# A change to a kernel

A Trainium2 kernel in Tile. Each change is traced through the code before it is run; then its result is given, and at the end why.

## The inputs

From the reference program:

~~~python
D_MODEL = 2048
BATCH = 1
SEQ = 512
DEPTH = 2
NORM_EPS = 1e-6
BLOCK = 128
LRU_WIDTH = 1024
LRU_BLOCKS = 8
LRU_BLOCK_DIM = LRU_WIDTH // LRU_BLOCKS
CONV_WIDTH = 4
LRU_C = 8.0
SWA_Q_HEADS = 16
SWA_KV_HEADS = 2
SWA_HEAD_DIM = 64
SWA_GROUP = SWA_Q_HEADS // SWA_KV_HEADS
SWA_WIDTH = SWA_Q_HEADS * SWA_HEAD_DIM
SWA_KV_WIDTH = SWA_KV_HEADS * SWA_HEAD_DIM
WINDOW = 128
EVEN_SPLITS = [LRU_WIDTH, LRU_WIDTH, SWA_WIDTH, SWA_KV_WIDTH, SWA_KV_WIDTH, SWA_WIDTH]
EVEN_IN = sum(EVEN_SPLITS)
EVEN_MIX = LRU_WIDTH + SWA_WIDTH
MLA_HEADS = 8
MLA_Q_RANK = 768
MLA_KV_RANK = 512
MLA_NOPE = 128
MLA_ROPE = 64
MLA_V = 128
MLA_WIDTH = MLA_HEADS * MLA_V
ROPE_THETA = 10000.0
DIFF_HEADS = 8
DIFF_QK = 64
DIFF_V = 2 * DIFF_QK
DIFF_QK_WIDTH = DIFF_HEADS * 2 * DIFF_QK
DIFF_WIDTH = DIFF_HEADS * DIFF_V
DIFF_LAYER_IDX = 1
DIFF_LAMBDA_INIT = 0.8 - 0.6 * math.exp(-0.3 * DIFF_LAYER_IDX)
ODD_IN = sum(ODD_SPLITS)
ODD_MIX = MLA_WIDTH + DIFF_WIDTH
~~~

The reference program's inputs, by name, type and shape:

~~~text
x: float32 [1, 512, 2048]
norm_gains: float32 [2, 2048]
final_norm_gain: float32 [2048]
l0_w_in: float32 [2048, 4352]
l0_conv_w: float32 [4, 1024]
l0_conv_b: float32 [1024]
l0_gate_x_w: float32 [8, 128, 128]
l0_gate_x_b: float32 [8, 128]
l0_gate_a_w: float32 [8, 128, 128]
l0_gate_a_b: float32 [8, 128]
l0_lru_lambda: float32 [1024]
l0_sinks: float32 [16]
l0_w_out: float32 [2048, 2048]
l1_w_in: float32 [2048, 6464]
l1_q_norm: float32 [768]
l1_w_uq: float32 [768, 1536]
l1_kv_norm: float32 [512]
l1_w_ukv: float32 [512, 2048]
l1_lambda_q1: float32 [64]
l1_lambda_k1: float32 [64]
l1_lambda_q2: float32 [64]
l1_lambda_k2: float32 [64]
l1_subln: float32 [128]
l1_w_out: float32 [2048, 2048]
~~~

## The kernel

This version passes the check below.

~~~python
import math
from contextlib import ExitStack
import numpy as np
import concourse.bass as bass
from concourse import mybir
from concourse._compat import with_exitstack
F32 = mybir.dt.float32
F32R = mybir.dt.float32r
AF = mybir.ActivationFunctionType
ALU = mybir.AluOpType
AX = mybir.AxisListType
P = 128
S = 512
D = 2048
KT = D // P
NB = S // P
EPS = 1e-6
NEG = -1e30
LAMBDA_INIT = 0.8 - 0.6 * math.exp(-0.3)
NSLOT = 76
DEBUG = False
MANUAL = {mybir.EngineType.PE, mybir.EngineType.Activation, mybir.EngineType.DVE}
C_G0, C_G1, C_GF = 0, 16, 32
C_CW = 48
C_CB = C_CW + 32
C_GXB = C_CB + 8
C_GAB = C_GXB + 8
C_LAM = C_GAB + 8
C_SINK = C_LAM + 8
C_QN = C_SINK + 16
C_KVN = C_QN + 6
C_SUB = C_KVN + 4
C_SGN = C_SUB + 1
C_DL = C_SGN + 1
NSM = C_DL + 256
class Interleave:
    def __init__(self):
        self.now = 0.0
        self.tasks = []
        self.n = 0
        self.busy = False
        self.forced = 0.0
        self.pace = 1.0
    def spawn(self, gen, delay=0.0):
        self.n += 1
        self.tasks.append((self.now + delay, self.n, gen))
    def _run(self, task):
        self.tasks.remove(task)
        try:
            d = next(task[2])
        except StopIteration:
            return
        self.tasks.append((self.now + d * self.pace, task[1], task[2]))
    def tick(self):
        if self.busy:
            return
        self.busy = True
        while True:
            ready = [t for t in self.tasks if t[0] <= self.now]
            if not ready:
                break
            self._run(min(ready, key=lambda t: t[:2]))
        self.busy = False
    def until(self, cond):
        while not cond():
            t = min(self.tasks, key=lambda t: t[:2])
            if t[0] > self.now:
                self.forced += t[0] - self.now
                self.now = t[0]
            self._run(t)
@with_exitstack
def trunk_kernel(ctx: ExitStack, tc, xT, w0, w0o, wg, w1, wuq, wuk, wuv, w1o, small, cst, outT):
    nc = tc.nc
    pe, act, dve, pool = nc.tensor, nc.scalar, nc.vector, nc.gpsimd
    cp = ctx.enter_context(tc.tile_pool(name="const", bufs=1))
    wp = ctx.enter_context(tc.tile_pool(name="wts", bufs=3))
    gp = ctx.enter_context(tc.tile_pool(name="gatew", bufs=2))
    bp = ctx.enter_context(tc.tile_pool(name="work", bufs=NSLOT))
    tp = ctx.enter_context(tc.tile_pool(name="tiny", bufs=24))
    ps = ctx.enter_context(tc.tile_pool(name="psum", bufs=2, space=bass.MemoryType.PSUM))
    E = mybir.EngineType
    if MANUAL:
        ctx.enter_context(tc.manual_schedule(engines=MANUAL))
    dp = ctx.enter_context(tc.tile_pool(name="scratch", bufs=1, space=bass.MemoryType.DRAM))
    il = Interleave()
    cnt = [0]
    def nm(s):
        cnt[0] += 1
        return f"{s}_{cnt[0]}"
    def wk(name, dt=F32):
        return bp.tile([P, S], dt, name=nm(name), tag="w")
    def tiny(n, name="t"):
        return tp.tile([P, n], F32, name=nm(name), tag="tiny")
    def bank(tag, name):
        return ps.tile([P, S], F32, name=nm(name), tag=tag, bufs=2)
    def mm(out, lhsT, rhs, start, stop):
        n = 1
        for d in rhs.shape[1:]:
            n *= d
        if rhs.dtype == F32R:
            il.now += n * 0.42e-3 if n >= 256 else 0.213
        else:
            il.now += n * 1.67e-3 + 0.005
        pe.matmul(out, lhsT, rhs, start=start, stop=stop, skip_group_check=True)
    def transpose(out, in_):
        il.now += 0.142
        pe.transpose(out, in_, ident)
    def high(dst, src):
        act.activation(dst, src, AF.Copy)
    def low(dst, src, h):
        dve.tensor_tensor(dst, src, h.bitcast(F32), ALU.subtract)
    def split(src, gain=None):
        h = wk("sh", F32R)
        l = wk("sl", F32R)
        if gain is None:
            high(h, src)
            low(l, src, h)
        else:
            act.activation(h, src, AF.Identity, scale=gain)
            dve.scalar_tensor_tensor(l, src, gain, h.bitcast(F32), ALU.mult, ALU.subtract)
        return h, l
    def mm3(out, wh, wl, x, start, stop):
        mm(out, wh, x[0], start, False)
        mm(out, wh, x[1], False, False)
        mm(out, wl, x[0], False, stop)
    pieces = []
    state = {"dma": 0, "split": 0}
    class Piece:
        def __init__(self, src, n, kept=False):
            self.src, self.n, self.kept = src, n, kept
            self.i = len(pieces)
            pieces.append(self)
        def load(self):
            self.raw = wp.tile([P, 1024], F32, name=nm("wr"), tag="wr")
            nc.sync.dma_start(self.raw[:, : self.n], self.src)
        def split(self):
            n = self.n
            if self.kept:
                self.parts = [split(self.raw[:, i : i + S]) for i in range(0, n, S)]
            else:
                h = wp.tile([P, 1024], F32R, name=nm("wh"), tag="wh")
                high(h[:, :n], self.raw[:, :n])
                l = wp.tile([P, 1024], F32R, name=nm("wl"), tag="wl")
                low(l[:, :n], self.raw[:, :n], h[:, :n])
                self.parts = [(h[:, i : i + S], l[:, i : i + S]) for i in range(0, n, S)]
            self.raw = None
        def ready(self):
            last = len(pieces) - 1
            while state["split"] <= min(self.i + 1, last):
                while state["dma"] <= min(state["split"] + 2, last):
                    pieces[state["dma"]].load()
                    state["dma"] += 1
                pieces[state["split"]].split()
                state["split"] += 1
        def get(self, off, n):
            h, l = self.parts[off // S]
            return h[:, off % S : off % S + n], l[:, off % S : off % S + n]
    jobs = []
    class Job:
        def __init__(self, parts, X, done, pre=None, norm=None, tag="mm", block=None, half=None):
            self.parts, self.X, self.done, self.pre, self.norm = parts, X, done, pre, norm
            self.tag, self.block, self.half = tag, block, half
            self.acc = None
            jobs.append(self)
        def step(self, j):
            pc, off, k = self.parts[j]
            pc.ready()
            il.until(lambda: self.X[k] is not None)
            x = self.X[k]
            out = self.acc
            start, stop = j == 0, j == len(self.parts) - 1
            if self.block is None:
                wh, wl = pc.get(off, P)
                if self.half is not None:
                    c = slice(256 * self.half, 256 * self.half + 256)
                    out, x = out[:, c], (x[0][:, c], x[1][:, c])
                mm3(out, wh, wl, x, start, stop)
            else:
                c = slice(self.block * P, (self.block + 1) * P)
                mm3(out, x[0][:, c], x[1][:, c], pc.get(off, S), start, stop)
            il.tick()
        def begin(self):
            if self.pre:
                self.pre()
            if self.acc is None:
                self.acc = bank(self.tag, "acc")
        def end(self):
            acc = self.acc
            if self.norm is None or self.norm.r is not None:
                self.done(acc)
            else:
                def wait():
                    while self.norm.r is None:
                        yield 0.5
                    self.done(acc)
                il.spawn(wait())
            il.tick()
        def run(self):
            self.begin()
            for j in range(len(self.parts)):
                self.step(j)
            self.end()
    def run_pair(a, b, n):
        m = len(a.parts) - n
        for j in (a, b):
            j.begin()
            for i in range(m):
                j.step(i)
        for j in (a, b):
            for i in range(m, m + n):
                j.step(i)
            j.end()
    def big_parts(wt, m, kept=False):
        parts = []
        for hf in range(2):
            pc = Piece(wt[m, hf], 1024, kept)
            parts += [(pc, j * P, hf * 8 + j) for j in range(8)]
        return parts
    def big_job(wt, m, X, done, pre=None, norm=None):
        return Job(big_parts(wt, m), X, done, pre, norm)
    def column_rstd(parts, n, rc, cols=None):
        cols = cols or range(NB)
        t = bank("pt", "rc")
        k = len(cols)
        for i, c in enumerate(cols):
            for j, s in enumerate(parts):
                mm(t[:, i : i + 1], s[:, c * P : (c + 1) * P], ones[:, 0:1], j == 0, j == len(parts) - 1)
        dve.tensor_scalar(rc, t[:, :k], 1.0 / n, EPS, ALU.mult, ALU.add)
        pool.tensor_tensor(rc, rc, nhalf[:, 0:1].to_broadcast([P, k]), ALU.pow)
    def broadcast(rc, k, out):
        rh = tp.tile([P, k], F32R, name=nm("rh"), tag="tinyr")
        rl = tp.tile([P, k], F32R, name=nm("rl"), tag="tinyr")
        dve.tensor_copy(rh, rc)
        low(rl, rc, rh)
        t = bank("pt", "rb")[:, : k * P]
        dgs = []
        for r in (rh, rl):
            dg = wk("dg", F32R)[:, : k * P]
            dve.tensor_tensor(dg.rearrange("p (b q) -> p b q", b=k),
                              ident.unsqueeze(1).to_broadcast([P, k, P]),
                              r.bitcast(F32).unsqueeze(2).to_broadcast([P, k, P]), ALU.mult)
            dgs.append(dg)
        yield 1.5
        mm(t, onesr, dgs[0], True, False)
        mm(t, onesr, dgs[1], False, True)
        out.append(t)
    class Norm:
        def __init__(self, n):
            self.acc, self.n, self.r = None, n, None
        def add(self, src):
            if self.acc is None:
                self.acc = wk("ss")
                act.activation(self.acc, src, AF.Square)
            else:
                sq = wk("sq")
                act.activation(sq, src, AF.Square)
                dve.tensor_tensor(self.acc, self.acc, sq, ALU.add)
        def finish(self):
            out = []
            self.col = cp.tile([P, NB], F32, name=nm("rcol"))
            column_rstd([self.acc], self.n, self.col)
            yield 2.0
            yield from broadcast(self.col, NB, out)
            yield 0.8
            r = wk("rstd")
            act.activation(r, out[0], AF.Copy)
            self.r = r
            self.acc = None
    sm = cp.tile([P, NSM], F32, name="sm")
    cc = cp.tile([P, 2 * P + 2 * P + S + 2 * S], F32, name="cc")
    ident = cc[:, 0:P]
    ones = cc[:, P : 2 * P]
    smask = cc[:, 2 * P : 4 * P]
    cmask = cc[:, 4 * P : 4 * P + S]
    cosT = cc[:, 4 * P + S : 4 * P + 2 * S]
    sinT = cc[:, 4 * P + 2 * S : 4 * P + 3 * S]
    nhalf = cp.tile([P, 1], F32, name="nhalf")
    pool.memset(nhalf, -0.5)
    onesr = cp.tile([P, P], F32R, name="onesr")
    g0 = cp.tile([P, KT], F32, name="g0")
    def col(c):
        return sm[:, c : c + 1]
    X0 = [None] * KT
    n0 = Norm(D)
    first = [bank("o", "acck"), bank("o", "accv")]
    W = {}
    def first_weights(m, q):
        raw = wk("fr")
        nc.sync.dma_start(raw, w0[m, q // 2][:, (q % 2) * S : (q % 2 + 1) * S])
        return raw
    pool.dma_start(g0, small[:, C_G0 : C_G0 + KT])
    xin = [None] * KT
    raws = {}
    def load_x(k):
        xin[k] = wk("xin")
        nc.sync.dma_start(xin[k], xT[k])
    raws[0, 0] = first_weights(0, 0)
    load_x(0)
    raws[1, 0] = first_weights(1, 0)
    for k in range(1, KT):
        if k % 4 == 3 and k < KT - 1:
            for m in range(2):
                raws[m, k // 4 + 1] = first_weights(m, k // 4 + 1)
        load_x(k)
    nc.sync.dma_start(sm, small)
    nc.sync.dma_start(cc, cst)
    def early(k):
        n0.add(xin[k])
        xin[k] = None
    for k in range(KT):
        if k % 4 == 0:
            W[0] = split(raws.pop((0, k // 4)))
        if k == 0:
            X0[k] = split(xin[k], g0[:, k : k + 1])
        if k % 4 == 0:
            W[1] = split(raws.pop((1, k // 4)))
        if k:
            X0[k] = split(xin[k], g0[:, k : k + 1])
        c = slice((k % 4) * P, (k % 4 + 1) * P)
        for m in range(2):
            mm3(first[m], W[m][0][:, c], W[m][1][:, c], X0[k], k == 0, k == KT - 1)
        if k >= 4 and k % 2 == 0:
            early(k // 2 - 2)
    W.clear()
    def first_norm():
        high(onesr, ones)
        for k in range(KT):
            if xin[k] is not None:
                n0.add(xin[k])
                xin[k] = None
                yield 0.75
        yield 1.0
        yield from keys_values()
    sp4 = cp.tile([P, 8], F32, name="sp4")
    nsink = cp.tile([P, 16], F32, name="nsink")
    lam = cp.tile([P, 1], F32, name="lam")
    subs = cp.tile([P, 1], F32, name="subs")
    def parameters():
        lam8 = sm[:, C_LAM : C_LAM + 8]
        na = tiny(8)
        dve.tensor_scalar(na, lam8, -1.0, None, ALU.mult)
        ab = tiny(8)
        dve.tensor_tensor(ab, na, lam8, ALU.max)
        ey = tiny(8)
        act.activation(ey, ab, AF.Exp, scale=-1.0)
        s1 = tiny(8)
        dve.tensor_scalar(s1, ey, 2.0, None, ALU.add)
        s2 = tiny(8)
        dve.reciprocal(s2, s1)
        sr = tiny(8)
        dve.tensor_tensor(sr, ey, s2, ALU.mult)
        sq2 = tiny(8)
        dve.tensor_tensor(sq2, sr, sr, ALU.mult)
        hp = tiny(8)
        dve.tensor_scalar(hp, sq2, 1.0 / 19.0, 1.0 / 17.0, ALU.mult, ALU.add)
        for j in (15, 13, 11, 9, 7, 5, 3, 1):
            dve.tensor_tensor(hp, hp, sq2, ALU.mult)
            dve.tensor_scalar(hp, hp, 1.0 / j, None, ALU.add)
        dve.tensor_tensor(hp, hp, sr, ALU.mult)
        relu = tiny(8)
        dve.tensor_scalar(relu, na, 0.0, None, ALU.max)
        dve.scalar_tensor_tensor(sp4, hp, 2.0, relu, ALU.mult, ALU.add)
        dve.tensor_scalar(sp4, sp4, 4.0, None, ALU.mult)
        dve.tensor_scalar(nsink, sm[:, C_SINK : C_SINK + 16], -1.0, None, ALU.mult)
        dl = cp.tile([P, 64], F32, name="dl")
        lame = []
        for j in range(2):
            acc = tiny(1)
            c = C_DL + 128 * j
            dve.tensor_tensor_reduce(dl, sm[:, c : c + 64], sm[:, c + 64 : c + 128], 1.0, 0.0, ALU.mult, ALU.add, acc)
            e = tiny(1)
            act.activation(e, acc, AF.Exp)
            lame.append(e)
        dve.scalar_tensor_tensor(lam, lame[0], LAMBDA_INIT, lame[1], ALU.add, ALU.subtract)
        dve.tensor_scalar(subs, col(C_SUB), 1.0 - LAMBDA_INIT, None, ALU.mult)
        yield 0
    def evac(acc, norm, name):
        assert norm.r is not None
        z = wk(name)
        dve.tensor_tensor(z, acc, norm.r, ALU.mult)
        return z
    def stacks(z):
        a, b = wk("qa", F32R), wk("qb", F32R)
        high(a[0:64], z[0:64])
        high(b[64:128], z[64:128])
        low(a[64:128], z[0:64], a[0:64])
        low(b[0:64], z[64:128], b[64:128])
        return a, b
    def stacked_scores(out, q, hh, qs, kh, kl, ks):
        r = slice(64 * hh, 64 * hh + 64)
        mm(out, q[:, qs], kh[:, ks], True, False)
        mm(out, q[r, qs], kl[r, ks], False, True)
    kh, kl, vs = [None] * 2, [None] * 2, [None] * 2
    def keys_values():
        yield from n0.finish()
        kz = evac(first[0], n0, "kz")
        vz = evac(first[1], n0, "vz")
        first.clear()
        yield 1.5
        t = bank("pt", "vt")
        for n in range(NB):
            transpose(t[:, n * P : (n + 1) * P], vz[:, n * P : (n + 1) * P])
        for g in range(2):
            r, q = slice(64 * g, 64 * g + 64), slice(64 - 64 * g, 128 - 64 * g)
            kh[g], kl[g] = wk("kh", F32R), wk("kl", F32R)
            high(kh[g][r], kz[r])
            high(kh[g][q], kz[r])
            low(kl[g][r], kz[r], kh[g][r])
            low(kl[g][q], kz[r], kh[g][r])
        yield 1.0
        t3 = t.rearrange("p (n f) -> p n f", n=NB)
        for g in range(2):
            v = wk("vs", F32R)
            v3 = v.rearrange("p (n f) -> p n f", n=NB)
            f = slice(64 * g, 64 * g + 64)
            high(v3[:, :, 0:64], t3[:, :, f])
            low(v3[:, :, 64:128], t3[:, :, f], v3[:, :, 0:64])
            vs[g] = v
    Y0 = [None] * 16
    hs, os_, zg = {}, {}, {}
    def lru(t, xp, gw):
        xc = wk("xc")
        cw = [col(C_CW + 8 * j + t) for j in range(4)]
        dve.tensor_scalar(xc, xp[:, 0:S], cw[0], col(C_CB + t), ALU.mult, ALU.add)
        for j in range(1, 4):
            dve.scalar_tensor_tensor(xc, xp[:, j : j + S], cw[j], xc, ALU.mult, ALU.add)
        yield 4.0
        gi, th = wk("gi"), wk("th")
        xs = split(xc)
        gh = gp.tile([P, 2 * P], F32R, name=nm("gh"), tag="gh", bufs=1)
        gl = gp.tile([P, 2 * P], F32R, name=nm("gl"), tag="gl", bufs=1)
        high(gh, gw)
        low(gl, gw, gh)
        yield 3.0
        for j, (dst, b) in enumerate(((gi, C_GXB), (th, C_GAB))):
            a = bank("sc", "ga")
            mm3(a, gh[:, j * P : (j + 1) * P], gl[:, j * P : (j + 1) * P], xs, True, True)
            act.activation(dst, a, AF.Sigmoid, bias=col(b + t))
        yield 2.0
        act.activation(th, th, AF.Tanh, scale=sp4[:, t : t + 1])
        dve.scalar_tensor_tensor(gi, gi, 2.0, xc, ALU.mult, ALU.mult)
        yield 1.0
        rec = wk("rec")
        dve.tensor_scalar(rec, th, 1.0, None, ALU.add)
        dve.reciprocal(rec, rec)
        sq = wk("sqt")
        act.activation(sq, th, AF.Sqrt)
        yield 3.0
        dve.tensor_tensor(sq, sq, rec, ALU.mult)
        dve.tensor_scalar(rec, rec, 2.0, -1.0, ALU.mult, ALU.add)
        dve.tensor_tensor(gi, gi, sq, ALU.mult)
        h = wk("h")
        dve.tensor_tensor_scan(h, rec, gi, 0.0, ALU.mult, ALU.add)
        hs[t] = h
    def swa(t, z):
        g = t // 4
        q = stacks(z)
        yield 3.5
        negm, den, prs = [], [], []
        for hh in range(2):
            negm.append(tiny(4, "negm"))
            den.append(tiny(4, "den"))
            prs.append([None, None])
        for half in range(2):
            for hh in range(2):
                hd = 2 * t + hh
                sc = bank("sc", "sc").rearrange("p (a b) -> p a b", a=2)
                pr = wk("pr").rearrange("p (a b) -> p a b", a=2)
                prs[hh][half] = pr
                for i in range(2):
                    n = 2 * half + i
                    k0 = max(n - 1, 0) * P
                    stacked_scores(sc[:, i], q[hh], hh, slice(n * P, (n + 1) * P), kh[g], kl[g], slice(k0, k0 + 2 * P))
                for i in range(2):
                    n = 2 * half + i
                    w, mk = (P, smask[:, P:]) if n == 0 else (2 * P, smask)
                    c = slice(n, n + 1)
                    dve.tensor_tensor_reduce(pr[:, i, :w], sc[:, i, :w], mk, -0.125, nsink[:, hd : hd + 1],
                                             ALU.add, ALU.min, negm[hh][:, c])
                    act.activation(pr[:, i, :w], pr[:, i, :w], AF.Exp, scale=-1.0,
                                   bias=negm[hh][:, c], accum_out=den[hh][:, c])
                yield 1.2
        for hh in range(2):
            es = tiny(4, "es")
            act.activation(es, negm[hh], AF.Exp, bias=col(C_SINK + 2 * t + hh))
            dve.tensor_tensor(den[hh], den[hh], es, ALU.add)
            dve.reciprocal(den[hh], den[hh])
            for n in range(NB):
                w = P if n == 0 else 2 * P
                pr = prs[hh][n // 2]
                dve.tensor_scalar(pr[:, n % 2, :w], pr[:, n % 2, :w], den[hh][:, n : n + 1], None, ALU.mult)
        yield 3.0
        def block(hh, n, cur):
            o = P if cur and n else 0
            return prs[hh][n // 2][:, n % 2, o : o + P]
        o0, o1 = bank("o", "o0"), bank("o", "o1")
        q0, q1 = (o.rearrange("p (h b q) -> p h b q", h=2, b=2) for o in (o0, o1))
        groups = [
            (0, [(0, 0, 1), (0, 1, 0), (1, 0, 1), (1, 1, 0)], [(o0, 0, S, True)]),
            (2, [(0, 2, 1), (0, 3, 0), (1, 2, 1), (1, 3, 0)], [(o1, 0, S, True)]),
            (1, [(0, 1, 1), (1, 1, 1), (0, 2, 0), (1, 2, 0)], [(q0[:, :, 1], 0, 256, False), (q1[:, :, 0], 256, 256, False)]),
            (3, [(0, 3, 1), (1, 3, 1)], [(q1[:, :, 1], 0, 256, False)]),
        ]
        pend = None
        def attend(j, ph, pl, outs):
            st = vs[g][:, j * P : (j + 1) * P]
            for o, c, n, first_ in outs:
                mm(o, st, ph[:, c : c + n], first_, False)
                mm(o, st, pl[:, c : c + n], False, True)
        for j, blks, outs in groups:
            pt = bank("pt", "pt")
            for i, b in enumerate(blks):
                transpose(pt[:, i * P : (i + 1) * P], block(*b))
            w = len(blks) * P
            ph, pl = wk("ph", F32R), wk("pl", F32R)
            high(ph[:, :w], pt[:, :w])
            low(pl[:, :w], pt[:, :w], ph[:, :w])
            yield 1.5
            if pend:
                attend(*pend)
            pend = (j, ph, pl, outs)
        yield 1.0
        attend(*pend)
        yield 1.0
        r = wk("so")
        A, B = slice(0, 64), slice(64, 128)
        for i, o in enumerate((o0, o1)):
            c = slice(256 * i, 256 * i + 256)
            act.activation(r[A, c], o[B, 0:256], AF.Copy)
            act.activation(r[B, c], o[A, 256:512], AF.Copy)
        yield 1.5
        for i, o in enumerate((o0, o1)):
            c = slice(256 * i, 256 * i + 256)
            dve.tensor_tensor(r[A, c], r[A, c], o[A, 0:256], ALU.add)
            dve.tensor_tensor(r[B, c], r[B, c], o[B, 256:512], ALU.add)
        os_[t] = r
    def gates0(t, za, zb):
        while t not in hs or t not in os_:
            yield 1.0
        act.activation(za, za, AF.Silu)
        act.activation(zb, zb, AF.Silu)
        yield 1.8
        dve.tensor_tensor(za, hs.pop(t), za, ALU.mult)
        dve.tensor_tensor(zb, os_.pop(t), zb, ALU.mult)
        Y0[2 * t] = za
        Y0[2 * t + 1] = zb
    def layer0_jobs(t):
        def x_done(acc):
            xp = gp.tile([P, S + 4], F32, name=nm("xp"), tag="xp", bufs=1)
            dve.memset(xp[:, 0:3], 0.0)
            dve.tensor_tensor(xp[:, 3 : 3 + S], acc, n0.r, ALU.mult)
            gw = gp.tile([P, 2 * P], F32, name=nm("gw"), tag="gw")
            pool.dma_start(gw, wg[t])
            il.spawn(lru(t, xp, gw), 0.5)
        def q_done(acc):
            il.spawn(swa(t, evac(acc, n0, "qz")), 1.0)
        zs = []
        def g_done(acc):
            zs.append(evac(acc, n0, "gz"))
            if len(zs) == 2:
                il.spawn(gates0(t, *zs), 1.0)
        big_job(w0, 2 + 4 * t, X0, x_done, None, n0)
        big_job(w0, 4 + 4 * t, X0, q_done, None, n0)
        big_job(w0, 3 + 4 * t, X0, g_done, None, n0)
        big_job(w0, 5 + 4 * t, X0, g_done, None, n0)
    il.spawn(first_norm())
    il.spawn(parameters(), 14.0)
    for t in range(8):
        layer0_jobs(t)
    class Output:
        def __init__(self, wt, Y, res, sink, count):
            self.Y, self.YS, self.res, self.xr = Y, [None] * 16, res, {}
            self.next = 0
            self.jobs = [big_job(wt, m, self.YS, self.done(m, sink), self.pre(m)) for m in range(count)]
        def split_next(self):
            k = self.next
            self.YS[k] = split(self.Y[k])
            self.Y[k] = None
            self.next += 1
        def splitter(self, upto, gap):
            while self.next < upto:
                while self.Y[self.next] is None:
                    yield 0.5
                self.split_next()
                yield gap
        def fetch(self, m):
            if m < 16 and m not in self.xr:
                self.xr[m] = wk("xr")
                pool.dma_start(self.xr[m], self.res[m])
        def pre(self, m):
            def f():
                if m == 0:
                    il.spawn(self.splitter(16, 0.65))
                self.fetch(m)
                self.fetch(m + 1)
            return f
        def done(self, m, sink):
            return lambda acc: sink(m, acc, self.xr.pop(m))
    x1d = dp.tile([16, P, S], F32, name="x1d")
    X1 = [None] * 16
    n1 = Norm(D)
    def sink0(m, acc, xr):
        dve.tensor_tensor(xr, acc, xr, ALU.add)
        pool.dma_start(x1d[m], xr)
        def post():
            X1[m] = split(xr, col(C_G1 + m))
            n1.add(xr)
            if m == 15:
                yield 1.5
                yield from n1.finish()
        il.spawn(post(), 0.8)
    O0 = Output(w0o, Y0, xT, sink0, 16)
    jobs[jobs.index(O0.jobs[0]) - 1].pre = lambda: il.spawn(O0.splitter(6, 1.3), 2.0)
    Y1 = [None] * 16
    def softmax_scores(sc, n, negm, sums, scale):
        nk = (n + 1) * P
        p = wk("p")
        dve.tensor_tensor_reduce(p[:, :nk], sc[:, :nk], cmask[:, S - nk :], -scale, 3e38, ALU.add, ALU.min, negm)
        act.activation(p[:, :nk], p[:, :nk], AF.Exp, scale=-1.0, bias=negm, accum_out=sums)
        return p
    def token_major(z, out):
        t = bank("pt", "vt")
        for n in range(NB):
            transpose(t[:, n * P : (n + 1) * P], z[:, n * P : (n + 1) * P])
        yield 0.8
        v = wk("v")
        act.activation(v, t, AF.Copy)
        out.append(v)
    def weighted(o, a, n, v):
        nk = (n + 1) * P
        pt = bank("pt", "pt")
        for b in range(n + 1):
            transpose(pt[:, b * P : (b + 1) * P], a[:, b * P : (b + 1) * P])
        aT = wk("aT")
        act.activation(aT[:, :nk], pt[:, :nk], AF.Copy)
        yield 1.5
        for b in range(n + 1):
            mm(o[:, n * P : (n + 1) * P], v[:, b * P : (b + 1) * P], aT[:, b * P : (b + 1) * P], b == 0, b == n)
    ods = {}
    junk = cp.tile([P, P], F32, name="junk")
    def diff(h, st):
        v = []
        yield from token_major(st["v"], v)
        v = v[0]
        yield 1.0
        q, kt, klow = st["q"], st["kh"], st["kl"]
        st.clear()
        o = bank("o", "do")
        ssq = tiny(NB, "ssq")
        def scores(n):
            nk = (n + 1) * P
            negm, sums, pp = tiny(2, "negm"), tiny(2, "sums"), []
            for c in range(2):
                sc = bank("sc", "sc")
                w = max(nk, 256)
                stacked_scores(sc[:, :w], q[c], c, slice(n * P, (n + 1) * P), kt[c], klow, slice(0, w))
                pp.append(softmax_scores(sc, n, negm[:, c : c + 1], sums[:, c : c + 1], 0.125))
            return pp, sums
        nxt = scores(0)
        yield 2.0
        for n in range(NB):
            (pp, sums), nk = nxt, (n + 1) * P
            if n < NB - 1:
                nxt = scores(n + 1)
            rr = tiny(2, "rr")
            dve.reciprocal(rr, sums)
            dve.tensor_tensor(rr[:, 1:2], rr[:, 1:2], lam, ALU.mult)
            dve.tensor_scalar(pp[1][:, :nk], pp[1][:, :nk], rr[:, 1:2], None, ALU.mult)
            dve.scalar_tensor_tensor(pp[0][:, :nk], pp[0][:, :nk], rr[:, 0:1], pp[1][:, :nk], ALU.mult, ALU.subtract)
            yield 3.0
            pt = bank("pt", "pt")
            for b in range(n + 1):
                transpose(pt[:, b * P : (b + 1) * P], pp[0][:, b * P : (b + 1) * P])
            aT = wk("aT")
            act.activation(aT[:, :nk], pt[:, :nk], AF.Copy)
            yield 1.5
            on = o[:, n * P : (n + 1) * P]
            for b in range(n + 1):
                mm(on, aT[:, b * P : (b + 1) * P], v[:, b * P : (b + 1) * P], b == 0, b == n)
            act.activation(junk, on, AF.Square, accum_out=ssq[:, n : n + 1])
        yield 1.0
        dve.tensor_scalar(ssq, ssq, 1.0 / P, EPS, ALU.mult, ALU.add)
        pool.tensor_tensor(ssq, ssq, nhalf[:, 0:1].to_broadcast([P, NB]), ALU.pow)
        yield 1.5
        osb = wk("osb")
        for n in range(NB):
            c = slice(n * P, (n + 1) * P)
            dve.tensor_scalar(osb[:, c], o[:, c], ssq[:, n : n + 1], None, ALU.mult)
        ods[h] = osb
    def diff_gate(h, z):
        while h not in ods:
            yield 1.0
        act.activation(z, z, AF.Silu)
        osb = ods.pop(h)
        t = bank("pt", "ot")
        for n in range(NB):
            transpose(t[:, n * P : (n + 1) * P], osb[:, n * P : (n + 1) * P])
        yield 1.2
        dve.scalar_tensor_tensor(z, z, subs, t, ALU.mult, ALU.mult)
        Y1[h] = z
    def diff_jobs(h):
        st = {}
        def q_done(acc):
            z = evac(acc, n1, "dq")
            def f():
                st["q"] = stacks(z)
                yield 0
            il.spawn(f(), 1.0)
        def k_done(acc):
            z = evac(acc, n1, "dk")
            def f():
                lo = wk("kl", F32R)
                a = [wk("kh", F32R), wk("kh", F32R)]
                for c in range(2):
                    r, s = slice(64 * c, 64 * c + 64), slice(64 - 64 * c, 128 - 64 * c)
                    high(a[c][r], z[r])
                    high(a[c][s], z[r])
                    low(lo[r], z[r], a[c][r])
                st["kh"], st["kl"] = a, lo
                yield 0
            il.spawn(f(), 1.0)
        def v_done(acc):
            st["v"] = evac(acc, n1, "dv")
            il.spawn(diff(h, st), 1.5)
        def g_done(acc):
            il.spawn(diff_gate(h, evac(acc, n1, "dg")), 1.0)
        big_job(w1, 4 * h, X1, q_done, None, n1)
        big_job(w1, 4 * h + 1, X1, k_done, None, n1)
        big_job(w1, 4 * h + 2, X1, v_done, None, n1)
        big_job(w1, 4 * h + 3, X1, g_done, None, n1)
    for h in range(8):
        diff_jobs(h)
    MG = [None] * 8
    def mla_gate_job(h):
        def done(acc):
            z = evac(acc, n1, "mg")
            def f():
                act.activation(z, z, AF.Silu)
                MG[h] = z
                yield 0
            il.spawn(f(), 1.0)
        big_job(w1, 32 + h, X1, done, None, n1)
    class Latent:
        def __init__(self, base, n, gcol):
            self.C, self.norm, self.n = [None] * n, Norm(n * P), n
            for j in range(n):
                big_job(w1, base + j, X1, self.done(j, gcol), None, n1)
        def done(self, j, gcol):
            def f(acc):
                z = evac(acc, n1, "cz")
                def g():
                    self.C[j] = split(z, col(gcol + j))
                    self.norm.add(z)
                    if j == self.n - 1:
                        yield 1.5
                        yield from self.norm.finish()
                    else:
                        yield 0
                il.spawn(g(), 1.0)
            return f
    KR = []
    def rope_key_done(acc):
        z = evac(acc, n1, "kr")
        def f():
            zs = wk("krs")
            for a, b in ((0, 32), (32, 0), (64, 96), (96, 64)):
                act.activation(zs[a : a + 32], z[b : b + 32], AF.Copy)
            yield 2.5
            dve.scalar_tensor_tensor(zs, zs, col(C_SGN), sinT, ALU.mult, ALU.mult)
            dve.tensor_tensor(z, z, cosT, ALU.mult)
            dve.tensor_tensor(z, z, zs, ALU.add)
            yield 1.5
            KR.extend(split(z))
        il.spawn(f(), 1.0)
    for h in range(5):
        mla_gate_job(h)
    LQ = Latent(45, 6, C_QN)
    LKV = Latent(41, 4, C_KVN)
    big_job(w1, 40, X1, rope_key_done, None, n1)
    for h in range(5, 8):
        mla_gate_job(h)
    qrs = {}
    VC = {}
    def value_jobs(g):
        pcs = [Piece(wuv[g, i], 1024) for i in range(2)]
        def done(n):
            def f(acc):
                v = wk("v")
                act.activation(v, acc, AF.Identity, scale=LKV.norm.col[:, n : n + 1])
                VC[g, n] = v
            return f
        for n in range(NB):
            Job([(pcs[k // 2], (k % 2) * S, k) for k in range(4)], LKV.C, done(n), None, LKV.norm, block=n)
    def rope_jobs(g):
        ab = []
        def done(acc):
            ab.append(evac(acc, LQ.norm, "ur"))
            if len(ab) == 2:
                il.spawn(f(*ab), 1.0)
        def f(a, b):
            ra, rb, t1, t2 = wk("ra"), wk("rb"), wk("rt"), wk("rt")
            dve.tensor_tensor(ra, a, cosT, ALU.mult)
            dve.tensor_tensor(t1, b, sinT, ALU.mult)
            dve.tensor_tensor(ra, ra, t1, ALU.subtract)
            yield 0.5
            dve.tensor_tensor(rb, b, cosT, ALU.mult)
            dve.tensor_tensor(t2, a, sinT, ALU.mult)
            dve.tensor_tensor(rb, rb, t2, ALU.add)
            for i in range(2):
                yield 1.0
                z = wk("qr")
                for j in range(2):
                    r = 32 * (2 * i + j)
                    act.activation(z[64 * j : 64 * j + 32], ra[r : r + 32], AF.Copy)
                    act.activation(z[64 * j + 32 : 64 * j + 64], rb[r : r + 32], AF.Copy)
                yield 3.0
                s = stacks(z)
                qrs[4 * g + 2 * i], qrs[4 * g + 2 * i + 1] = s
        for i in range(2):
            pc = Piece(wuq[8 + 2 * g + i][:, :768], 768)
            Job([(pc, j * P, j) for j in range(6)], LQ.C, done, None, LQ.norm)
    core = [0]
    def mla(h, st):
        while h not in qrs or not KR or "q" not in st or "k" not in st or h > core[0] + 1:
            yield 0.5
        q, k, qr = st["q"], st["k"], qrs.pop(h)
        st.clear()
        hh = h % 2
        r = slice(64 * hh, 64 * hh + 64)
        vc = slice((h % 4) * P, (h % 4 + 1) * P)
        v = [VC[h // 4, n] for n in range(NB)]
        if h % 4 == 3:
            for n in range(NB):
                del VC[h // 4, n]
        o = bank("o", "mo")
        def scores(n):
            w = max((n + 1) * P, 256)
            qs = slice(n * P, (n + 1) * P)
            sc = bank("sc", "sc")
            out = sc[:, :w]
            mm3(out, q[0][:, qs], q[1][:, qs], (k[0][:, :w], k[1][:, :w]), True, False)
            mm(out, qr[:, qs], KR[0][:, :w], False, False)
            mm(out, qr[r, qs], KR[1][r, :w], False, True)
            sums = tiny(1, "sums")
            return softmax_scores(sc, n, tiny(1, "negm"), sums, 192.0 ** -0.5), sums
        nxt = scores(0)
        yield 2.0
        for n in range(NB):
            (p, sums), nk = nxt, (n + 1) * P
            if n < NB - 1:
                nxt = scores(n + 1)
            dve.reciprocal(sums, sums)
            dve.tensor_scalar(p[:, :nk], p[:, :nk], sums, None, ALU.mult)
            yield 2.0
            pt = bank("pt", "pt")
            for b in range(n + 1):
                transpose(pt[:, b * P : (b + 1) * P], p[:, b * P : (b + 1) * P])
            aT = wk("aT")
            act.activation(aT[:, :nk], pt[:, :nk], AF.Copy)
            yield 1.5
            for b in range(n + 1):
                mm(o[:, n * P : (n + 1) * P], v[b][:, vc], aT[:, b * P : (b + 1) * P], b == 0, b == n)
        core[0] += 1
        yield 0.8
        dve.tensor_tensor(MG[h], o, MG[h], ALU.mult)
        Y1[8 + h] = MG[h]
    def mla_jobs(h, pk):
        st = {}
        def q_done(acc):
            z = evac(acc, LQ.norm, "qn")
            def f():
                st["q"] = split(z)
                yield 0
            il.spawn(f(), 1.0)
        def k_done(acc):
            z = evac(acc, LKV.norm, "kn")
            def f():
                st["k"] = split(z)
                yield 0
            il.spawn(f(), 1.0)
            il.spawn(mla(h, st), 2.5)
        pc = Piece(wuq[h][:, :768], 768)
        Job([(pc, j * P, j) for j in range(6)], LQ.C, q_done, None, LQ.norm)
        Job([(pk, (h % 2) * S + j * P, j) for j in range(4)], LKV.C, k_done, None, LKV.norm)
    for h in range(8):
        if h % 4 == 0:
            rope_jobs(h // 4)
            value_jobs(h // 4)
        if h % 2 == 0:
            pk = Piece(wuk[h // 2], 1024)
        mla_jobs(h, pk)
    X2 = [None] * 16
    n2 = Norm(D)
    TAIL = 3
    outs = {}
    def sink1(m, acc, xr):
        dve.tensor_tensor(xr, acc, xr, ALU.add)
        X2[m] = xr
        def post():
            n2.add(xr)
            yield 0
        il.spawn(post(), 0.8)
    O1 = Output(w1o, Y1, x1d, sink1, 16 - TAIL)
    def finish(half, parts):
        c = slice(256 * half, 256 * half + 256)
        rc = cp.tile([P, 2], F32, name=nm("rcf"))
        column_rstd(parts, D, rc, [2 * half, 2 * half + 1])
        yield 2.0
        out = []
        yield from broadcast(rc, 2, out)
        yield 0.5
        for m0, n in ((0, 4), (4, 4), (8, 4), (12, 2), (14, 2)):
            st = wp.tile([P, 1024], F32, name=nm("st"), tag="wr").rearrange("p (m t) -> p m t", m=4)
            for m in range(m0, m0 + n):
                dve.scalar_tensor_tensor(st[:, m - m0], X2[m][:, c], col(C_GF + m), out[0], ALU.mult, ALU.mult)
                yield 0.4
            nc.sync.dma_start(outT[m0 : m0 + n].rearrange("m p t -> p m t")[:, :, c], st[:, :n])
    def tail_done(m, half):
        c = slice(256 * half, 256 * half + 256)
        def f(acc):
            if half == 0:
                X2[m] = O1.xr.pop(m)
            x = X2[m][:, c]
            dve.tensor_tensor(x, acc[:, c], x, ALU.add)
            def post():
                sq = wk("sq")
                act.activation(sq[:, c], x, AF.Square)
                if m < 15:
                    dve.tensor_tensor(n2.acc[:, c], n2.acc[:, c], sq[:, c], ALU.add)
                    yield 0
                else:
                    yield 0.5
                    yield from finish(half, [n2.acc, sq])
            il.spawn(post(), 0.4)
        return f
    tails = []
    for i, m in enumerate(range(16 - TAIL, 16)):
        tails.append((m, big_parts(w1o, m, m < 15), "mm" if i < 2 else "o"))
    for half in range(2):
        for i, (m, parts, tag) in enumerate(tails):
            pre = (lambda m: (lambda: (O1.fetch(m), O1.fetch(m + 1))))(m) if half == 0 else None
            j = Job(parts, O1.YS, tail_done(m, half), pre, tag=tag, half=half)
            if half == 0:
                outs[m] = j
            else:
                def share(m=m, j=j):
                    j.acc = outs[m].acc
                j.pre = share
    skip = None
    for i, j in enumerate(jobs):
        if j is O1.jobs[0]:
            run_pair(j, jobs[i + 1], 3)
            skip = jobs[i + 1]
        elif j is not skip:
            j.run()
    il.until(lambda: not il.tasks)
    if DEBUG:
        print("forced", il.forced, "clock", il.now)
def _ranges(*spans):
    return np.concatenate([np.arange(a, b) for a, b in spans])
def _tiles0():
    q, k, v, g = 2048, 3072, 3200, 3328
    out = [_ranges((k, k + 128)), _ranges((v, v + 128))]
    for t in range(8):
        out.append(_ranges((t * 128, t * 128 + 128)))
        out.append(_ranges((1024 + t * 128, 1024 + t * 128 + 128)))
        out.append(_ranges((q + t * 128, q + t * 128 + 128)))
        out.append(_ranges((g + t * 128, g + t * 128 + 128)))
    return out
def _tiles1():
    cq, ckv, kr, mg, dq, dk, dv, dg = 0, 768, 1280, 1344, 2368, 3392, 4416, 5440
    out = []
    for h in range(8):
        for b in (dq, dk, dv, dg):
            out.append(_ranges((b + 128 * h, b + 128 * h + 128)))
    for h in range(8):
        out.append(_ranges((mg + 128 * h, mg + 128 * h + 128)))
    out.append(_ranges((kr, kr + 64), (kr, kr + 64)))
    for j in range(4):
        out.append(_ranges((ckv + 128 * j, ckv + 128 * j + 128)))
    for j in range(6):
        out.append(_ranges((cq + 128 * j, cq + 128 * j + 128)))
    return out
def _pack(w, tiles, rows=None):
    if rows is not None:
        w = w[rows]
    out = np.empty((len(tiles), w.shape[0] // 1024, 128, 1024), w.dtype)
    for i, c in enumerate(tiles):
        p = w[:, c].reshape(-1, 8, 128, 128).transpose(0, 2, 1, 3)
        out[i] = p.reshape(p.shape[0], 128, 1024)
    return out
def _pack_small(w, cols):
    p = w[:, cols].reshape(-1, 128, len(cols)).transpose(1, 0, 2)
    return p.reshape(128, -1)
def _constants():
    i = np.arange(128)
    ident = np.eye(128, dtype=np.float32)
    ones = np.ones((128, 128), np.float32)
    rel = i[:, None] + 128 - np.arange(256)[None, :]
    smask = np.where((rel >= 0) & (rel < 128), np.float32(0), np.float32(NEG))
    cmask = np.zeros((128, 512), np.float32)
    cmask[:, 384:] = np.where(i[None, :] <= i[:, None], np.float32(0), np.float32(NEG))
    freq = np.float32(10000.0) ** (-np.arange(32, dtype=np.float32) / np.float32(32))
    ang = freq[:, None] * np.arange(512, dtype=np.float32)[None, :]
    cos = np.tile(np.cos(ang.astype(np.float64)).astype(np.float32), (4, 1))
    sin = np.tile(np.sin(ang.astype(np.float64)).astype(np.float32), (4, 1))
    sgn = np.tile(np.repeat(np.array([-1, 1], np.float32), 32), 2)
    return np.ascontiguousarray(np.concatenate([ident, ones, smask, cmask, cos, sin], 1)), sgn
def kernel(x, norm_gains, final_norm_gain,
           l0_w_in, l0_conv_w, l0_conv_b, l0_gate_x_w, l0_gate_x_b, l0_gate_a_w, l0_gate_a_b,
           l0_lru_lambda, l0_sinks, l0_w_out,
           l1_w_in, l1_q_norm, l1_w_uq, l1_kv_norm, l1_w_ukv,
           l1_lambda_q1, l1_lambda_k1, l1_lambda_q2, l1_lambda_k2, l1_subln, l1_w_out):
    import concourse.bacc as _bacc
    import concourse.tile as _tile
    from concourse.bass_utils import run_bass_kernel_spmd as _run
    A = np.asarray
    x = A(x)
    xT = np.ascontiguousarray(x[0].T).reshape(16, 128, 512)
    plain = [np.arange(128 * m, 128 * m + 128) for m in range(16)]
    w0 = _pack(A(l0_w_in), _tiles0())
    rows0 = np.concatenate([_ranges((128 * t, 128 * t + 128), (1024 + 128 * t, 1152 + 128 * t)) for t in range(8)])
    w0o = _pack(A(l0_w_out), plain, rows0)
    wg = np.ascontiguousarray(np.concatenate([A(l0_gate_x_w), A(l0_gate_a_w)], axis=2))
    w1 = _pack(A(l1_w_in), _tiles1())
    rows1 = np.concatenate([np.arange(1024, 2048), np.arange(1024)])
    w1o = _pack(A(l1_w_out), plain, rows1)
    uq = A(l1_w_uq)
    wuq = np.zeros((12, 128, 1024), uq.dtype)
    for h in range(8):
        wuq[h, :, :768] = _pack_small(uq, np.arange(192 * h, 192 * h + 128))
    for g in range(2):
        for i in range(2):
            cols = _ranges(*[(192 * h + 128 + 32 * i, 192 * h + 160 + 32 * i) for h in range(4 * g, 4 * g + 4)])
            wuq[8 + 2 * g + i, :, :768] = _pack_small(uq, cols)
    ukv = A(l1_w_ukv)
    wuk = np.stack([
        np.concatenate([_pack_small(ukv, np.arange(256 * h, 256 * h + 128)) for h in (2 * i, 2 * i + 1)], 1)
        for i in range(4)])
    wuv = np.stack([
        _pack_small(ukv, _ranges(*[(256 * h + 128, 256 * h + 256) for h in range(4 * g, 4 * g + 4)]))
        .reshape(128, 2, 1024).transpose(1, 0, 2) for g in range(2)])
    cst, sgn = _constants()
    def cols(v):
        return A(v).reshape(-1, 128).T
    def rep(v):
        return np.broadcast_to(A(v)[None, :], (128, A(v).shape[0]))
    small = np.ascontiguousarray(np.concatenate([
        cols(A(norm_gains)[0]), cols(A(norm_gains)[1]), cols(final_norm_gain),
        *[cols(A(l0_conv_w)[j]) for j in range(4)], cols(l0_conv_b),
        A(l0_gate_x_b).T, A(l0_gate_a_b).T, cols(l0_lru_lambda), rep(l0_sinks),
        cols(l1_q_norm), cols(l1_kv_norm), cols(l1_subln), sgn[:, None],
        rep(l1_lambda_q1), rep(l1_lambda_k1), rep(l1_lambda_q2), rep(l1_lambda_k2)], axis=1))
    arrays = {"xT": xT, "w0": w0, "w0o": w0o, "wg": wg, "w1": w1, "wuq": wuq, "wuk": wuk, "wuv": wuv, "w1o": w1o,
              "small": small, "cst": cst}
    arrays = {k: np.ascontiguousarray(v) for k, v in arrays.items()}
    nc = _bacc.Bacc("TRN2", target_bir_lowering=False, num_devices=1)
    args = [nc.dram_tensor("in_" + k, v.shape, mybir.dt.from_np(v.dtype), kind="ExternalInput").ap()
            for k, v in arrays.items()]
    out = nc.dram_tensor("outT", (16, 128, 512), F32, kind="ExternalOutput").ap()
    with _tile.TileContext(nc) as tc:
        trunk_kernel(tc, *args, out)
    r = _run(nc, [{"in_" + k: v for k, v in arrays.items()}], core_ids=[0])
    o = r.results[0]["outT"].reshape(2048, 512)
    return np.ascontiguousarray(o.T).reshape(1, 512, 2048)
~~~

## The check

Each version is built for the chip and then run in the instruction-level simulator with its race detector on. The run must end, and the outputs must be finite and agree with the reference within bounds. A version can fail by a data race, a semaphore race, a deadlock, NaN or inf, wrong values, a read of memory that it has not written, or a refusal by the build. The simulator fills memory that was never written with NaN and refuses most reads of bytes that still belong to an earlier tile. Tile gives a tile its slot at its first write; tiles of one tag take their slots in the order in which the code first writes them, while other ready work may be reordered; a deadlock over slots is found when the kernel is built.

## Change 1, to the kernel above

~~~diff
--- before.py
+++ after.py
@@ -19,6 +19,11 @@
 LAMBDA_INIT = 0.8 - 0.6 * math.exp(-0.3)
 NSLOT = 76
 DEBUG = False
+AHEAD = 2
+PRE = 8
+SWAY = 2.0
+O1GAP = 2.0
+O1HEAD = 5
 MANUAL = {mybir.EngineType.PE, mybir.EngineType.Activation, mybir.EngineType.DVE}
 C_G0, C_G1, C_GF = 0, 16, 32
 C_CW = 48
@@ -146,7 +151,7 @@
             self.raw = None
         def ready(self):
             last = len(pieces) - 1
-            while state["split"] <= min(self.i + 1, last):
+            while state["split"] <= min(self.i + AHEAD, last):
                 while state["dma"] <= min(state["split"] + 2, last):
                     pieces[state["dma"]].load()
                     state["dma"] += 1
@@ -210,14 +215,14 @@
             for i in range(m, m + n):
                 j.step(i)
             j.end()
-    def big_parts(wt, m, kept=False):
+    def big_parts(wt, m, kept=(False, False)):
         parts = []
         for hf in range(2):
-            pc = Piece(wt[m, hf], 1024, kept)
+            pc = Piece(wt[m, hf], 1024, kept[hf])
             parts += [(pc, j * P, hf * 8 + j) for j in range(8)]
         return parts
-    def big_job(wt, m, X, done, pre=None, norm=None):
-        return Job(big_parts(wt, m), X, done, pre, norm)
+    def big_job(wt, m, X, done, pre=None, norm=None, kept=(False, False)):
+        return Job(big_parts(wt, m, kept), X, done, pre, norm)
     def column_rstd(parts, n, rc, cols=None):
         cols = cols or range(NB)
         t = bank("pt", "rc")
@@ -479,7 +484,7 @@
                                              ALU.add, ALU.min, negm[hh][:, c])
                     act.activation(pr[:, i, :w], pr[:, i, :w], AF.Exp, scale=-1.0,
                                    bias=negm[hh][:, c], accum_out=den[hh][:, c])
-                yield 1.2
+                yield SWAY
         for hh in range(2):
             es = tiny(4, "es")
             act.activation(es, negm[hh], AF.Exp, bias=col(C_SINK + 2 * t + hh))
@@ -568,10 +573,11 @@
     for t in range(8):
         layer0_jobs(t)
     class Output:
-        def __init__(self, wt, Y, res, sink, count):
+        def __init__(self, wt, Y, res, sink, count, held=0):
             self.Y, self.YS, self.res, self.xr = Y, [None] * 16, res, {}
             self.next = 0
-            self.jobs = [big_job(wt, m, self.YS, self.done(m, sink), self.pre(m)) for m in range(count)]
+            self.jobs = [big_job(wt, m, self.YS, self.done(m, sink), self.pre(m), None, (False, m < held))
+                         for m in range(count)]
         def split_next(self):
             k = self.next
             self.YS[k] = split(self.Y[k])
@@ -587,10 +593,10 @@
             if m < 16 and m not in self.xr:
                 self.xr[m] = wk("xr")
                 pool.dma_start(self.xr[m], self.res[m])
-        def pre(self, m):
+        def pre(self, m, gap=0.65):
             def f():
-                if m == 0:
-                    il.spawn(self.splitter(16, 0.65))
+                if m == 0 and self.res is xT:
+                    il.spawn(self.splitter(16, gap))
                 self.fetch(m)
                 self.fetch(m + 1)
             return f
@@ -610,7 +616,7 @@
                 yield from n1.finish()
         il.spawn(post(), 0.8)
     O0 = Output(w0o, Y0, xT, sink0, 16)
-    jobs[jobs.index(O0.jobs[0]) - 1].pre = lambda: il.spawn(O0.splitter(6, 1.3), 2.0)
+    jobs[jobs.index(O0.jobs[0]) - 1].pre = lambda: il.spawn(O0.splitter(PRE, 0.9), 1.0)
     Y1 = [None] * 16
     def softmax_scores(sc, n, negm, sums, scale):
         nk = (n + 1) * P
@@ -782,7 +788,7 @@
     qrs = {}
     VC = {}
     def value_jobs(g):
-        pcs = [Piece(wuv[g, i], 1024) for i in range(2)]
+        pcs = [Piece(wuv[g, i], 1024, True) for i in range(2)]
         def done(n):
             def f(acc):
                 v = wk("v")
@@ -864,7 +870,7 @@
         yield 0.8
         dve.tensor_tensor(MG[h], o, MG[h], ALU.mult)
         Y1[8 + h] = MG[h]
-    def mla_jobs(h, pk):
+    def mla_jobs(h):
         st = {}
         def q_done(acc):
             z = evac(acc, LQ.norm, "qn")
@@ -881,14 +887,15 @@
             il.spawn(mla(h, st), 2.5)
         pc = Piece(wuq[h][:, :768], 768)
         Job([(pc, j * P, j) for j in range(6)], LQ.C, q_done, None, LQ.norm)
-        Job([(pk, (h % 2) * S + j * P, j) for j in range(4)], LKV.C, k_done, None, LKV.norm)
+        pc = Piece(wuk[h], S)
+        Job([(pc, j * P, j) for j in range(4)], LKV.C, k_done, None, LKV.norm)
+    heads = []
     for h in range(8):
         if h % 4 == 0:
             rope_jobs(h // 4)
             value_jobs(h // 4)
-        if h % 2 == 0:
-            pk = Piece(wuk[h // 2], 1024)
-        mla_jobs(h, pk)
+        heads.append(len(jobs))
+        mla_jobs(h)
     X2 = [None] * 16
     n2 = Norm(D)
     TAIL = 3
@@ -900,7 +907,7 @@
             n2.add(xr)
             yield 0
         il.spawn(post(), 0.8)
-    O1 = Output(w1o, Y1, x1d, sink1, 16 - TAIL)
+    O1 = Output(w1o, Y1, x1d, sink1, 16 - TAIL, 2)
     def finish(half, parts):
         c = slice(256 * half, 256 * half + 256)
         rc = cp.tile([P, 2], F32, name=nm("rcf"))
@@ -933,9 +940,10 @@
                     yield from finish(half, [n2.acc, sq])
             il.spawn(post(), 0.4)
         return f
+    jobs[heads[O1HEAD]].pre = lambda: il.spawn(O1.splitter(16, O1GAP))
     tails = []
     for i, m in enumerate(range(16 - TAIL, 16)):
-        tails.append((m, big_parts(w1o, m, m < 15), "mm" if i < 2 else "o"))
+        tails.append((m, big_parts(w1o, m, (m < 15, m < 15)), "mm" if i < 2 else "o"))
     for half in range(2):
         for i, (m, parts, tag) in enumerate(tails):
             pre = (lambda m: (lambda: (O1.fetch(m), O1.fetch(m + 1))))(m) if half == 0 else None
@@ -1034,9 +1042,7 @@
             cols = _ranges(*[(192 * h + 128 + 32 * i, 192 * h + 160 + 32 * i) for h in range(4 * g, 4 * g + 4)])
             wuq[8 + 2 * g + i, :, :768] = _pack_small(uq, cols)
     ukv = A(l1_w_ukv)
-    wuk = np.stack([
-        np.concatenate([_pack_small(ukv, np.arange(256 * h, 256 * h + 128)) for h in (2 * i, 2 * i + 1)], 1)
-        for i in range(4)])
+    wuk = np.stack([_pack_small(ukv, np.arange(256 * h, 256 * h + 128)) for h in range(8)])
     wuv = np.stack([
         _pack_small(ukv, _ranges(*[(256 * h + 128, 256 * h + 256) for h in range(4 * g, 4 * g + 4)]))
         .reshape(128, 2, 1024).transpose(1, 0, 2) for g in range(2)])
~~~

### Trace

1. The hunks in order.
 - New constants `AHEAD`, `PRE`, `SWAY`, `O1GAP`, `O1HEAD`.
 - `ready`: pieces are split up to `self.i + AHEAD`; touches tags `wr`, `wh`, `wl` (3 slots each).
 - `big_parts`/`big_job`: `kept` becomes a pair indexed by half.
 - `swa`: yield 1.2 becomes 2.0, in a loop of tiles `w` and banks `sc`.
 - `Output`: `held`; second halves of jobs m < held are kept in tag `w`. `pre` spawns the splitter only when `res is xT`.
 - O0's early splitter: 8 entries, gap 0.9, delay 1.0.
 - `value_jobs`: pieces kept, in tag `w`.
 - `mla_jobs`: one 512-wide `wuk[h]` piece per head; `heads` records job indices.
 - O1 gets `held=2`; its splitter is spawned from job `heads[5]`; tails pass a pair.
 - Host: `wuk` has 8 entries of [128, 512].

2. Does AHEAD=2 overrun the three `wh`/`wl` slots? `ready` on piece i splits i+2, so i, i+1, i+2 are held and the new tile takes the slot of i-1. ACT's `high(h[:, :n], ...)` then waits for PE's last read of i-1. For a plain job, those matmuls precede `ready(i)` in PE order and depend on no later ACT work, so there is no cycle. The danger is confined to pieces read again after a later piece is readied.

3. Pieces read again, first case: `value_jobs`. Job n reads `pcs[0]`, `pcs[1]`; job n+1 reads `pcs[0]` again. With pieces v0, v1, q, k, readying v1 splits k. If all used `wh`, v0, v1, q would fill three slots and k would wait for v0, read again later in PE order: a cycle. `Piece(wuv[g, i], 1024, True)` puts v0 and v1 in tag `w`, so `wh` holds only q, k and the older rope pieces. Closed.

4. Second case: the former shared `pk`. The new `pc = Piece(wuk[h], S)` is made after the q piece, used by one job, and piece order equals job order. Closed.

5. Third case: `run_pair(j, jobs[i + 1], 3)`. Pieces a0, a1, b0, b1, c0, c1. Steps are a 0..12 (a0, a1), b 0..12 (b0, b1), a 13..15 (a1), b 13..15 (b1). Readying b1 splits c0 and c1. With `(False, m < held)` and held=2, a1 and b1 sit in `w`; `wh` sees a0, b0, c0, c1, and c1 takes a0's slot, already fully read. Fourth case, tails: m=13, 14 kept in both halves; m=15's two pieces are the last, so nothing displaces them in three slots during the second half. Closed.

6. Raw loads: `state["dma"] <= min(state["split"] + 2, last)` is unchanged, so three raws at most. `finish` takes `wr` slots for `st` only after the last pieces were split. Closed.

7. Shapes. `_pack_small(ukv, 128 columns)` with 512 rows gives [128, 4·128] = [128, 512]. `load` writes `raw[:, :512]`, the split reads `[:512]`, parts has one entry, and `get(j*P, P)` with j < 4 uses `parts[0]`. Head h uses `wuk[h]`, columns 256h..256h+127, as before. Value pieces: `get(0 or 512, 512)` finds parts 0 and 1, whole kept tiles. Operands remain F32R SBUF for PE. Correct.

8. Control wiring. Does O1's splitter still start? `pre` skips it since `res` is `x1d`, and `jobs[heads[O1HEAD]].pre` spawns it; `heads[5]` is head 5's q job, whose `pre` was None, and `begin` calls it. O1 steps use `il.until` on YS, which keeps the splitter running. `split_next` runs in index order, after `splitter` has waited for `Y[self.next]`; Y1[8+h] is assigned after the DVE multiply is issued. For O0, two splitters can coexist, but entries 0..7 come from t = 0..3, so the first is not stuck; no yield lies between its check and `split_next`. Closed.

9. SWAY. swa runs about 1+3.5+8+3+6+1+1+1.5 = 25 units after its job, against about 41 for the four jobs of one t; the `o` banks of t are done before t+1 needs them. Each `sc` bank's write, DVE read and ACT follow-up are issued with no yield between, so bank order is acyclic. At t=7, `w` holds X0 32, keys/values 6, n0.r 1, Y0 about 14, swa/lru about 8: near 61. The PRE splits add one tile each while the last job releases about 1.4 X0 pairs per gap. No trouble.

10. Do the 76 `w` slots suffice around `rope_jobs(1)`/`value_jobs(1)`? Fixed: Y1 diff 8, MG/Y1 8, LQ.C 12, LKV.C 8, two rstd, KR 2, VC group 0 4, kept value pieces 8 = 52. An mla core takes about 23 units plus tick delay, two at a time by `h > core[0] + 1`. When rope's `f` runs, heads 2 and 3 are active: q, k, qr 5 each and p/next 2 each = 14, plus a, b, ra, rb, t about 5: about 71. Later VC group 1 adds 4 while a, b and head 2's q, k leave. Estimate 71 to 73.

11. Earlier in that window, at the rope jobs' start, heads 1, 2, 3 may overlap: head 1 late (about 3), head 2 7, head 3 waiting 5, with only v0 (4) kept and no rope temporaries: 48+15 = 63, plus little. Below 76.

12. Heads 5 to 7 with O1's early splitting: each split is net +1 (two written, Y1 freed). Fixed: Y1/MG 16, LQ.C 12, LKV.C 8, rstd 2, KR 2, VC 4 = 44; the value pieces are already released. By the time q7 starts, roughly 10 to 12 splits: 54 to 56. Head 4 late 3, head 5 6, head 6 waiting 4, three qr, one z: 17. Total 71 to 73. q7 then frees 12 LQ.C tiles step by step, before a1's kept 4 tiles are split at k7's `ready`. Under 76, though only by a few.

13. O1 pair: YS up to 32, held 8, xr 3, head 7's leftovers and VC about 12: under 60. Tail: YS 32, X2 about 16, kept 16, acc, sq, dg about 4: 68. Both fit.

14. Weighing. Every re-read piece sits in kept tiles, shapes agree and every YS entry has a producer. Tile orders the accesses, so no race is introduced. The riskiest spot is the `w` pool at steps 10 and 12, where a hand count gives about 73 of 76; an error of four tiles could be a slot deadlock. The count is closed by `h > core[0] + 1` and the 2.0 gap. Forecast: a pass, with deadlock as the main alternative.

Verdict before the run: it passes the check (chance of passing: 77 in 100).

### Result

The version passed the check.

## Why change 1 passed

A near version deadlocked:

~~~text
DeadlockException: Deadlock detected!
Tile wr_1857_9904 (needed by I-9905, InstDMACopy from kernel.py::140) is waiting for a slot of tag 'wr' of pool 'wts' (bufs=3); all of that tag's slots are held by wr_1823_9771, wr_1826_9777, wr_1837_9829.
Tile wh_1838_9831 (needed by I-9832, InstActivation from kernel.py::114) is waiting for a slot of tag 'wh' of pool 'wts' (bufs=3); all of that tag's slots are held by wh_1802_9675, wh_1824_9773, wh_1827_9779.
If the tiles on a line above must be live at the same time, raise bufs= for their tag or give some of them another tag.
  line 1070, in kernel: with _tile.TileContext(nc) as tc:
~~~

From that version to this one:

~~~diff
--- before.py
+++ after.py
@@ -871,5 +871,5 @@
         dve.tensor_tensor(MG[h], o, MG[h], ALU.mult)
         Y1[8 + h] = MG[h]
-    def mla_jobs(h, pk):
+    def mla_jobs(h):
         st = {}
         def q_done(acc):
@@ -888,5 +888,6 @@
         pc = Piece(wuq[h][:, :768], 768)
         Job([(pc, j * P, j) for j in range(6)], LQ.C, q_done, None, LQ.norm)
-        Job([(pk, (h % 2) * S + j * P, j) for j in range(4)], LKV.C, k_done, None, LKV.norm)
+        pc = Piece(wuk[h], S)
+        Job([(pc, j * P, j) for j in range(4)], LKV.C, k_done, None, LKV.norm)
     heads = []
     for h in range(8):
@@ -894,8 +895,6 @@
             rope_jobs(h // 4)
             value_jobs(h // 4)
-        if h % 2 == 0:
-            pk = Piece(wuk[h // 2], 1024)
         heads.append(len(jobs))
-        mla_jobs(h, pk)
+        mla_jobs(h)
     X2 = [None] * 16
     n2 = Norm(D)
@@ -1044,7 +1043,5 @@
             wuq[8 + 2 * g + i, :, :768] = _pack_small(uq, cols)
     ukv = A(l1_w_ukv)
-    wuk = np.stack([
-        np.concatenate([_pack_small(ukv, np.arange(256 * h, 256 * h + 128)) for h in (2 * i, 2 * i + 1)], 1)
-        for i in range(4)])
+    wuk = np.stack([_pack_small(ukv, np.arange(256 * h, 256 * h + 128)) for h in range(8)])
     wuv = np.stack([
         _pack_small(ukv, _ranges(*[(256 * h + 128, 256 * h + 256) for h in range(4 * g, 4 * g + 4)]))
~~~

The place most likely to break is the pair of three-slot tags `wh`/`wl` once `ready` runs two pieces ahead (`AHEAD = 2`). By the code, readying piece i splits through i+2, so i, i+1 and i+2 fill the three slots. That is safe when every read of i-1, and of every earlier piece in these tags, comes earlier in code order. `pc = Piece(wuk[h], S)` gives each k job its own piece, read in piece order; the other pieces read again are kept in tag `w`, except the two of m = 15, which are the last pieces, so no later piece needs their slots.

The near version shared one piece between two heads. Its order was pk, q_h, q_{h+1}, pk', q_{h+2}. Readying q_{h+1} split q_{h+2} while pk (still needed by k_{h+1}), q_{h+1} and pk' were all unread or partly read: four live tiles. This fits the message: `wh_1838_9831` likely is q_{h+2}, and `wh_1802_9675`, `wh_1824_9773`, `wh_1827_9779` likely pk, q_{h+1} and pk'. The waiting I-9832 is the ACT copy in `high`. ACT order is manual, so later ACT results that interleaved PE work needs likely sit behind it. The message does not name that closing link.

The `wr` line likely follows: a raw tile such as `wr_1823_9771` stays held until its blocked split reads it.

On a chip. No chip run of this version is shown, and a pass in the simulator leaves that open.

The trace in hindsight. The forecast was right. Steps 2 and 4 decided it: step 2 gave the rule that the displaced piece i-1 must be fully read, and step 4 saw that each k piece now has one job and follows job order. Step 4 did not say that keeping the shared piece under `AHEAD = 2` would have failed.

Step 5 is false in "Readying b1 splits c0 and c1": with a0, a1, b0, b1 as pieces 0 to 3, readying b0 splits c0 (piece 4) and readying b1 splits only c1 (piece 5). Its conclusion stands. Step 14 is false in "Every re-read piece sits in kept tiles": the two pieces of m = 15 are read in both halves and stay in `wh`/`wl`, which is safe only because, as step 5 says, no piece comes after them.

Steps 10 to 13 rest on timing estimates. The pass settles that 76 `w` slots suffice, not the estimated 71 to 73. Step 14 put the risk there; the near version's message names `wr` and `wh` instead.

To carry over. When a prefetch distance grows over a fixed number of slots, list pieces in creation order and check, at each `ready` that splits a new piece, that every piece outside the new window has had its last read; a piece shared by two later jobs can break this unless it is stored elsewhere or no later piece needs its slot.
